# A change to a kernel

A Trainium2 kernel in Tile. Each change is traced through the code before it is run; then its result is given, and at the end why.

## The inputs

From the reference program:

~~~python
D_MODEL = 1024
BATCH = 1
SEQ = 1024
DEPTH = 1
CHUNK = 64
Q_BLOCK = 128
NORM_EPS = 1e-6
MLA_HEADS = 8
MLA_Q_RANK = 384
MLA_KV_RANK = 256
MLA_NOPE = 64
MLA_ROPE = 32
MLA_QK_DIM = MLA_NOPE + MLA_ROPE
MLA_V = 64
ROPE_THETA = 10000.0
FOX_HEADS = 8
FOX_HEAD_DIM = 64
FOX_WIDTH = FOX_HEADS * FOX_HEAD_DIM
SSM_HEADS = 16
SSM_HEAD_DIM = 64
SSM_INNER = SSM_HEADS * SSM_HEAD_DIM
SSM_GROUPS = 2
SSM_STATE = 128
SSM_CONV = 4
SSM_XBC = SSM_INNER + 2 * SSM_GROUPS * SSM_STATE
D_FF = 2816
FFN_CONV = 3
N_BRANCH = 3
MLA_OUT = MLA_HEADS * MLA_V
MLA_IN = MLA_Q_RANK + MLA_KV_RANK + MLA_ROPE
FOX_IN = 3 * FOX_WIDTH + FOX_HEADS
SSM_IN = SSM_INNER + SSM_XBC + SSM_HEADS
GATE_IN = N_BRANCH * D_MODEL
D_IN = MLA_IN + FOX_IN + SSM_IN + GATE_IN
kernel_name = "hybrid_mla_fox_ssd_gated_block"
~~~

The reference program's inputs, by name, type and shape:

~~~text
x: float32 [1, 1024, 1024]
positions: int32 [1, 1024]
norm_mix_g: float32 [1, 1024]
w_in: float32 [1, 1024, 7864]
b_gate: float32 [1, 3072]
mla_q_norm_g: float32 [1, 384]
mla_w_uq: float32 [1, 384, 768]
mla_kv_norm_g: float32 [1, 256]
mla_w_ukv: float32 [1, 256, 1024]
mla_q_gain: float32 [1, 96]
mla_k_gain: float32 [1, 96]
fox_q_gain: float32 [1, 64]
fox_k_gain: float32 [1, 64]
fox_b_f: float32 [1, 8]
ssm_conv_w: float32 [1, 4, 1536]
ssm_conv_b: float32 [1, 1536]
ssm_dt_bias: float32 [1, 16]
ssm_A_log: float32 [1, 16]
ssm_D: float32 [1, 16]
ssm_norm_g: float32 [1, 1024]
w_br_mla: float32 [1, 512, 1024]
w_br_fox: float32 [1, 512, 1024]
w_br_ssm: float32 [1, 1024, 1024]
w_out: float32 [1, 1024, 1024]
norm_ffn_g: float32 [1, 1024]
ffn_w_up: float32 [1, 1024, 5632]
ffn_conv_w: float32 [1, 3, 5632]
ffn_conv_b: float32 [1, 5632]
ffn_w_down: float32 [1, 2816, 1024]
~~~

## The kernel

This version passes the check below. Parts that the changes do not touch are left out, as marked.

~~~python
import math
from contextlib import ExitStack
import numpy as np
import concourse.bass as bass
import concourse.tile as tile
from concourse import mybir
from concourse.masks import make_identity
from concourse._compat import with_exitstack
F32 = mybir.dt.float32
F32R = mybir.dt.float32r
BF16 = mybir.dt.bfloat16
I32 = mybir.dt.int32
# ... lines 13 to 17 left out
P = 128
D = 1024
S = 1024
NT = S // P
# ... lines 22 to 29 left out
NFH = NFF // 2
# ... lines 31 to 33 left out
def block_kernel(ctx: ExitStack, tc: tile.TileContext, x, positions, norm_mix_g, w_in, b_gate,
# ... lines 35 to 57 left out
    q_h, k_h = (scratch([8, 104, S], n) for n in ("q_h", "k_h"))
    q_l, k_l = (scratch([8, 96, S], n) for n in ("q_l", "k_l"))
    fq_h, fk_l = (scratch([8, 64, S], n) for n in ("fq_h", "fk_l"))
    fq_l, fk_h = (scratch([8, 68, S], n) for n in ("fq_l", "fk_h"))
    v_d = scratch([S, 8, P], "v_d")
    fv_d = scratch([S, 8, P], "fv_d")
    z_d = scratch([S, D], "z_d")
    xbc_d = scratch([12, P, S], "xbc_d")
    g_d = [scratch([NK, P, S], f"g_d{b}") for b in range(3)]
    att_d = [scratch([512, S], f"att_d{b}") for b in range(2)]
    cum_d = scratch([P, P], "cum_d")
    ys_d = scratch([NK, P, S], "ys_d")
    x2_d = scratch([NT, P, D], "x2_d")
    act_d = scratch([NFF, P, S], "act_d")
# ... lines 72 to 79 left out
    G.affine_select(out=tri, in_=ones, compare_op=ALU.is_ge, fill=0.0, base=0,
                    pattern=[[1, P]], channel_multiplier=-1)
    strict = const([P, P], F32, "strict")
    G.affine_select(out=strict, in_=ones, compare_op=ALU.is_gt, fill=0.0, base=0,
# ... lines 84 to 86 left out
    G.affine_select(out=mfox, in_=mfox, compare_op=ALU.is_ge, fill=NEG, base=0,
# ... lines 88 to 104 left out
    def split(h, l, src, he=None, le=None):
        he = he or A
        le = le or V
        i = A.activation(h, src, AF.Copy) if he is A else he.tensor_copy(h, src)
# ... lines 109 to 199 left out
    def rope_tables(rp):
# ... lines 201 to 229 left out
        def reduced(n, c):
            k = rround(n, c / TWO_PI)
            r = None
            for pc, p2 in zip(parts(c), CP):
                d = radd(rts(n, pc, 0.0), rts(k, -p2, 0.0))
                r = d if r is None else radd(r, d)
# ... lines 236 to 255 left out
        yield
# ... lines 257 to 259 left out
    def columns(rp):
# ... lines 261 to 278 left out
        yield
# ... lines 280 to 285 left out
        for dst, srcs in ((pc_f1, (ffn_conv_w[:, 0, :], ffn_conv_w[:, 1, :])),
# ... lines 287 to 290 left out
            yield
# ... lines 292 to 307 left out
    with ExitStack() as p0:
# ... lines 309 to 414 left out
        def latent(t):
            for k0, k1 in ((0, 3), (3, 5)):
                pt = tps()
                for k in range(k0, k1):
                    T.transpose(pt[:, k - k0, :], cns[t][:, k * P:(k + 1) * P], ident)
                A.activation(ch[t][:, k0:k1, :], pt[:, 0:k1 - k0, :], AF.Copy)
                V.tensor_sub(cl[t][:, k0:k1, :], pt[:, 0:k1 - k0, :], f32(ch[t][:, k0:k1, :]))
        def part(p, n, wh, wl, t, k0, k1):
            th, tl = tok(hnh, t), tok(hnl, t)
            for k in range(k0, k1):
# ... lines 425 to 427 left out
        def wsteps(pcs):
# ... lines 429 to 432 left out
            for hl, src in pcs:
# ... lines 434 to 436 left out
                if len(raws) > 6:
                    yield
                    one()
            while raws:
                yield
                one()
        def q_mm(t, qn, tag="mm", between=None):
# ... lines 444 to 448 left out
            if between is not None:
# ... lines 450 to 455 left out
        def queries(t, between=None):
            p1s[t] = acc("cq")
            part(p1s[t], 384, w1h, w1l, t, 0, 6)
            if between is not None:
# ... lines 460 to 521 left out
    with ExitStack() as pm:
        fvp = pm.enter_context(TP("fvp", 1))
        mp = pm.enter_context(TP("mp", 2))
# ... lines 525 to 583 left out
        def heads_out(t, src, col, dsts):
            for g in range(2):
# ... lines 586 to 593 left out
                for dst, st in zip(dsts, (sh, sl)):
                    SY.dma_start(dst[4 * g:4 * g + 4, 0:96, t * P:(t + 1) * P].rearrange("h d s -> d h s"), f32(st))
# ... lines 596 to 603 left out
        def pieces(h, l, srcs, shape):
            raws = []
            for i, (hs, ls, src) in enumerate(srcs):
# ... lines 607 to 609 left out
                if i > 0:
                    yield
                    split_here(*raws.pop(0))
            yield
# ... lines 614 to 624 left out
        def values():
            nonlocal step
            i = next(fxv)
            if i == NT:
                for _ in step:
                    pass
                vcols.append(v2)
            fox_values(i)
            next(step, None)
        def first_heads():
            heads_k(0)
            values()
            heads_q(0)
        for t in range(NT):
# ... lines 639 to 648 left out
            if t == 1 or t > 2:
                values()
# ... lines 651 to 655 left out
            if t < 3:
                values()
            if t > 1:
                heads_k(t - 1)
                values()
# ... lines 661 to 666 left out
        units = 0
        def fx_bank():
            return acc("fx", "mv" if units % 3 == 2 else "mm")
        def fx_part(p, t, k0, k1, wh, wl):
            th, tl = tok(hnh, t), tok(hnl, t)
            for k in range(k0, k1):
# ... lines 673 to 675 left out
        for t in range(6):
# ... lines 677 to 680 left out
            units = t
            fx_head.append(fx_bank())
            fx_part(fx_head[t], t, 0, 4, lambda k: w0[0][:, k, :], lambda k: w0[1][:, k, :])
        units = 0
    pmla.close()
    pfl = ctx.enter_context(ExitStack())
    fpl = pfl.enter_context(TP("fill", 2, side="right"))
# ... lines 688 to 691 left out
        w_first.append([fpl.tile([P, 2, 512], F32R, name=uid(n_), tag=n_) for n_ in ("wh", "wl")])
# ... lines 693 to 705 left out
    yv, yn, e, rec, s_, s2, q_, mn = (ft(n) for n in ("yv", "yn", "e", "rec", "s_", "s2", "q_", "mn"))
# ... lines 707 to 711 left out
    V.tensor_mul(s_, e, rec)
    V.tensor_mul(s2, s_, s_)
# ... lines 714 to 716 left out
    V.scalar_tensor_tensor(out=q_, in0=q_, scalar=1.0, in1=s_, op0=ALU.add, op1=ALU.mult)
# ... lines 718 to 724 left out
    def gate_sums():
# ... lines 726 to 728 left out
        yield
# ... lines 730 to 737 left out
        Fh, Fl = (fp.tile([8, S], F32R, name=n, tag=n) for n in ("Fh", "Fl"))
        yield
# ... lines 740 to 746 left out
        for r in range(4):
            for dst, c in ((fq_l, neg), (fk_h, ones[0:8, :])):
                if (dst is fq_l) == (r < 2):
# ... lines 750 to 753 left out
        for dst, half, value in ((q_h, 0, NEG), (k_h, 1, 1.0)):
            rows_ = fp.tile([8, NT, 2, 64], F32, name=uid("mrow"), tag="mrow")
            G.memset(rows_, 0.0)
            G.affine_select(out=rows_[:, :, half, :], in_=rows_[:, :, half, :], compare_op=ALU.not_equal,
                            fill=value, base=0, pattern=[[-1, NT], [0, 64]], channel_multiplier=1)
            pin(SY.dma_start(dst[:, 96:104, :].rearrange("h r s -> r h s"),
                             rows_.rearrange("r t a s -> r (t a s)").unsqueeze(1).to_broadcast([8, 8, S])))
# ... lines 761 to 766 left out
        yield
# ... lines 768 to 777 left out
        yield
# ... lines 779 to 781 left out
        yield
# ... lines 783 to 788 left out
    def down_flush():
        while down_stores:
            down_stores.pop(0)()
    def down_sums(tiles):
# ... lines 793 to 802 left out
        for c, s_ in ((0, s12), (2, s34)):
            down_stores.append(lambda c=c, s_=s_: tc.keep_in_program_order(
                SY.dma_start(wsum_d[k, :, c:c + 2, :], s_)))
    with ExitStack() as px:
# ... lines 807 to 839 left out
        def qk_pair(ps, ss):
# ... lines 841 to 844 left out
            for i, p in enumerate(ps):
# ... lines 846 to 848 left out
                yield qn
        def qk_out(qn, which, t):
# ... lines 851 to 858 left out
            for dst, st in zip(((fq_h, fq_l), (fk_h, fk_l))[which], (sh, sl)):
                dv_ = dst.rearrange("(a b) d s -> b d a s", b=2)
                for b in range(2):
                    SY.dma_start(dv_[b, 0:64, :, t * P:(t + 1) * P], f32(st[64 * b:64 * b + 64, :, :]))
# ... lines 863 to 867 left out
        for n, (which, c0) in enumerate(chunks):
            wh, wl = getter(w, n, 0), getter(w, n, 1)
            w = []
            for t in range(NT):
                if units in DOWN_FOX:
                    down_sums([fpl.tile([P, 2, 512], F32, name=uid("ws"), tag="t4", bufs=4) for _ in range(4)])
                elif units == DOWN_FOX[-1] + 3:
# ... lines 875 to 879 left out
                p = fx_head[t] if units < 6 else fx_bank()
                fx_part(p, t, 4 if units < 6 else 0, NK, wh, wl)
                units += 1
# ... lines 883 to 895 left out
                if units >= 8:
# ... lines 897 to 905 left out
    def load_w(pool, src, nk=NK, behind=None):
# ... lines 907 to 911 left out
        if behind is not None:
# ... lines 913 to 922 left out
    def run_until(us):
        while queue:
            h = min(queue, key=lambda e: e[0])
            if h[0] > us:
                return
            queue.remove(h)
            h[2]()
    def force(h):
        if h is not None and any(e is h for e in queue):
            run_until(h[0])
    class Ring:
        def __init__(self, pool, shape, dt, tag, bufs):
            self.a = (pool, shape, dt, tag, bufs)
            self.last = []
        def get(self):
            pool, shape, dt, tag, bufs = self.a
            if len(self.last) >= bufs:
                force(self.last[-bufs][0])
            self.last.append([None])
            return pool.tile(shape, dt, name=uid(tag), tag=tag, bufs=bufs), self.last[-1]
    f_t4 = Ring(fpl, [P, S], F32, "t4", 4)
    f_wr, f_wh, f_wl = (Ring(fpl, [P, NK, P], d, n, 2) for n, d in (("wr", F32), ("wh", F32R), ("wl", F32R)))
    f_ps = [Ring(psf, [P, 512], F32, "mm", 1)]
# ... lines 946 to 959 left out
    def conv_done(j, u, ul, t0):
# ... lines 961 to 975 left out
        for d in (1, 2, 3):
            for c0, c1 in ((512, S), (d, 512)):
                step(2.0, tap(d, c0, c1))
        for c0, c1 in ((0, 512), (512, S)):
            step(1.6, lambda c0=c0, c1=c1: pin(A.activation(u[:, c0:c1], a[:, c0:c1], AF.Tanh)))
        step(1.1, out(0, 512))
        al[0] = step(1.0, out(512, S))
        ul[0] = step(0.0, lambda: SY.dma_start(xbc_d[j], u))
    gate_behind = [None]
    def gate_tanh(o, i, b):
        t = A.activation(o, i, AF.Tanh, bias=b, scale=0.5)
        if gate_behind[0] is not None:
            behind_(t, gate_behind[0])
    def all_fill():
        conv = [("c", j, C_XBC + j * P) for j in range(12)]
        gates = [(b, j, C_G + b * D + j * P) for b in (1, 0, 2) for j in range(NK)]
        blocks = [e for n in range(12) for e in (conv[n], gates[n])] + gates[12:]
        nxt = fill_load(blocks[0][2], True)
        for n, (kind, j, c0) in enumerate(blocks):
            wh, wl, rl = nxt
            if n + 1 < len(blocks):
                nxt = fill_load(blocks[n + 1][2], n == 0)
            force(rl[0])
            u, ul = f_t4.get()
            for half in range(2):
                f_half[0] += 1
                ps, pl = f_ps[f_half[0] % len(f_ps)].get()
                hs = slice(512 * half, 512 * half + 512)
                for k in range(NK):
                    for i, (a, b) in enumerate(((wh, hnh), (wh, hnl), (wl, hnh))):
                        T.matmul(ps, a[:, k, :], b[half][:, k, :], start=(k == 0 and i == 0),
                                 stop=(k == NK - 1 and i == 2))
                    if (k + 1) % grain[0] == 0 and k < NK - 1:
                        yield 0.65 * grain[0]
                if kind == "c":
                    fn = lambda ps=ps, hs=hs, u=u: A.activation(u[:, hs], ps, AF.Copy)
                else:
                    fn = lambda ps=ps, hs=hs, u=u, r=8 * kind + j: gate_tanh(u[:, hs], ps, pc_g[:, r:r + 1])
                wait = 50.0 if n == len(blocks) - 1 and half == 1 else 0.0
                pl[0] = later(wait + 1.4, fn)
                if half == 1:
                    if kind == "c":
                        conv_done(j, u, ul, 2.2)
                    else:
                        ul[0] = later(wait + 2.0, lambda u=u, g=g_d[kind][j]: SY.dma_start(g, u))
                t_h = clk[0]
                yield 0.65 * grain[0]
                for _ in range(4):
                    if len(f_ps) == 1 and clk[0] - t_h < 1.5 + 0.65 * grain[0]:
                        yield 0.0
    grain = [2]
    fill = all_fill()
    owed = [0.0]
    def advance(gen):
        c = next(gen, None)
        if c is not None:
            clk[0] += c
            run_until(clk[0])
        return c
    held, tp_next = [], []
    def flush():
        while held:
            held.pop(0)()
    def prog(e):
        return e[3] + (1.0 - e[3]) * e[2] / e[1]
    def merge(streams, fill_us):
        st = [[e[0], max(e[1], 0.01), 0.0, e[2] if len(e) > 2 else 0.0] for e in streams]
        owed[0] += fill_us
        if owed[0] > 0.65:
            st.append([fill, owed[0], 0.0, 0.0])
        while st:
            s_ = min(st, key=prog)
            if s_[0] is fill and s_[2] >= s_[1] - 0.65:
                owed[0] -= s_[2]
                st.remove(s_)
                continue
            if held:
                v = [e for e in st if e[0] in tp_next]
                if v and prog(v[0]) <= prog(s_) + 0.15:
                    s_ = v[0]
                else:
                    flush()
            c = advance(s_[0])
            if c == 0.0:
                rest = [e for e in st if e is not s_ and not (e[0] is fill and e[2] >= e[1] - 0.65)]
                if rest:
                    s_ = min(rest, key=prog)
                    c = advance(s_[0])
            if c is None:
# ... lines 1065 to 1070 stand in the diff
        o = Head()
        o.br, o.h = br, h
        if (8 * br + h) % 2 == 0:
            t = [e[:, i, :] for e in (w0p.tile([P, 2, S], F32R, name=uid(n), tag=n) for n in ("w0h", "w0l"))
                 for i in range(2)]
        else:
            t = [pool.tile([P, S], F32R, name=uid(n), tag=n, bufs=1) for n in ("qk0", "qk1", "qk2", "qk3")]
        if br == 0:
            parts = ((0, 0, k_h), (1, 0, k_l), (2, 0, q_h), (3, 0, q_l))
            kh, kl, qh, ql = (e[0:96] for e in t)
            o.passes = ((t[2][0:104], t[0][0:104]), (qh, kl), (ql, kh))
        else:
            parts = ((0, 0, fk_h), (1, 0, fk_h[:, 0:64, :]), (1, 64, fk_l), (2, 0, fq_h), (2, 64, fq_h), (3, 0, fq_l))
            o.passes = ((t[2], t[1]), (t[3][0:68], t[0][0:68]))
        for i, r, src in parts:
            n = src.shape[1]
            SY.dma_start(f32(t[i][r:r + n, :]), src[h])
        return o
    def load_values(pool, o):
        o.vv = pool.tile([P, NT, P], F32R, name=uid("vv"), tag="vv")
        SY.dma_start(f32(o.vv), (v_d, fv_d)[o.br].rearrange("(t p) h c -> p t h c", p=P)[:, :, o.h, :])
    def row_chunks(i):
        n = i + 1
        if n <= 4:
            return [(0, n * P)]
        c = (n + 1) // 2 if n < 8 else 4
        return [(0, c * P), (c * P, n * P)]
    def score_row(o, i, pn):
        flush()
        n = i + 1
        chunks = row_chunks(i)
        p_, _ = a_pm.get()
        nmx, _ = a_nmx.get()
        rs, rl = a_rs.get()
        qs = slice(i * P, i * P + P)
        ps, pl = a_s.get()
        z = 512 - chunks[0][1] if len(chunks) == 2 else 0
        row = ps[:, z:z + n * P]
        for ci, (a, b) in enumerate(chunks):
            w = max(b - a, 256)
            last = ci == len(chunks) - 1
            for i_, (q_, k_) in enumerate(o.passes):
                T.matmul(ps[:, z + a:z + a + w], q_[:, qs], k_[:, a:a + w], start=i_ == 0,
                         stop=(o.br == 0 or not last) and i_ == len(o.passes) - 1)
            c = len(o.passes) * w / 2400
            if not last:
                yield c
        pn.append((p_, rl))
        def finish(t0=0.0):
            if o.br == 1:
                T.matmul(row[:, n * P - P:n * P], identb, mfox, start=False, stop=True)
            later(t0 + 0.15, lambda: V.reduce_max(nmx[:, 0:1], row, axis=AX, negate=True))
            t1 = t0 + 0.4 + 0.135 * n
            pl[0] = later(t1, lambda: A.activation(p_[:, 0:n * P], row, AF.Exp, bias=nmx[:, 0:1],
                                                   accum_out=rs[:, 0:1]))
            def norm():
                V.reciprocal(rs[:, 1:2], rs[:, 0:1])
                G.tensor_scalar(p_[:, 0:n * P], p_[:, 0:n * P], rs[:, 1:2], 0.0, op0=ALU.mult, op1=ALU.add)
            rl[0] = later(t1 + 0.6 + 0.11 * n, norm)
        if o.br == 0:
            finish(c)
            yield c
        else:
            held.append(finish)
            yield c + 0.05
    def scores(o, jp, pn):
        for i in (2 * jp, 2 * jp + 1):
            yield from score_row(o, i, pn)
    def values(o, jp, pn, me):
        po = o_acc[:, jp % 2, :]
        def pv(kp, th, tl):
            full = kp < jp
            k0, k1 = 2 * kp, 2 * kp + 1
            T.matmul(po, o.vv[:, k0, :], th[:, 0:256], start=kp == 0, stop=False)
            if full:
                T.matmul(po, o.vv[:, k1, :], th[:, 256:512], start=False, stop=False)
                T.matmul(po, o.vv[:, k1, :], tl[:, 256:512], start=False, stop=False)
            else:
                T.matmul(po[0:64, 128:256], o.vv[:, k1, 0:64], th[:, 256:384], start=False, stop=False)
                T.matmul(po[0:64, 128:256], o.vv[:, k1, 64:128], th[:, 256:384], start=False, stop=False)
                T.matmul(po[0:64, 128:256], o.vv[:, k1, 0:64], tl[:, 256:384], start=False, stop=False)
            T.matmul(po, o.vv[:, k0, :], tl[:, 0:256], start=False, stop=not full)
        def done():
            o1, l1 = a_o1.get()
            o2, l2 = a_o2.get()
            later(0.5, lambda: A.activation(o1, po[64:128, :], AF.Copy))
            t_done[0] = clk[0]
            def fin():
                V.tensor_add(o2, po[0:64, :], o1)
                SY.dma_start(att_d[o.br][o.h * 64:o.h * 64 + 64, jp * 256:jp * 256 + 256], o2)
            l1[0] = l2[0] = o_last[jp % 2] = later(0.9, fin)
        flush()
        for _, rl in pn:
            force(rl[0])
        for k0 in range(0, jp + 1, 2):
            flush()
            tp_next.clear()
            cs = 0.0
            for kp in range(k0, min(k0 + 2, jp + 1)):
                pt, pl = a_tp.get()
                off = 0
                for k in (2 * kp, 2 * kp + 1):
                    for qi in ((0, 1) if k <= 2 * jp else (1,)):
                        T.transpose(pt[:, off:off + P], pn[qi][0][:, k * P:k * P + P], ident)
                        off += P
                th, _ = a_th.get()
                tl, _ = a_tl.get()
                cs += 0.11 * off / P
                later(cs + 0.05, lambda th=th, pt=pt, off=off: A.activation(th[:, :off], pt[:, :off], AF.Copy))
# ... lines 1180 to 1191 stand in the diff
    pend = []
    o_last = [None, None]
    t_done = [0.0]
    def run_pv():
        pv, kp, th, tl, pl, jp, done = pend.pop(0)
        force(pl[0])
        if kp == 0:
            force(o_last[jp % 2])
        pv(kp, th, tl)
        if done is not None:
            done()
    def cost_s(jp, n=3):
# ... lines 1204 to 1215 stand in the diff
        a_o2 = Ring(atp, [64, 256], F32, "o2", 4)
        a_s = Ring(psp, [P, S], F32, "s", 2)
        a_tp = Ring(psp, [P, 512], F32, "tp", 2)
        o_acc = psp.tile([P, 2, 256], F32, name="o", tag="o")
# ... lines 1220 to 1248 stand in the diff
                clk[0] += 0.44
                run_until(clk[0])
            run_until(clk[0] + 3.0)
    pw0.close()
    f_ps.append(Ring(psg.enter_context(TP("psfill2", 1, space=PSUM)), [P, 512], F32, "mm", 1))
    scaled = [None]
    ys_stores = []
    pfr = ExitStack()
    frp = pfr.enter_context(TP("frp", 1, side="right"))
    with ExitStack() as ps__:
        pool = ps__.enter_context(TP("ssp", 2))
        psp = ps__.enter_context(TP("pss", 1, space=PSUM))
        Db = bcast(ssm_D[0], 16, "Db", pool)
        def load_rows(o, c):
            o.row = pool.tile([P, 16, P], F32, name=uid("row"), tag="row")
            for g in range(2):
                SY.dma_start(o.row[:, 8 * g:8 * g + 8, :],
                             cum_d[16 * c + 8 * g:16 * c + 8 * g + 8, :].partition_broadcast(P))
        def load_bc(o, c):
            o.bc = pool.tile([P, 4, P], F32, name=uid("bc"), tag="bc", bufs=3)
            SY.dma_start(o.bc, xbc_d[8:12, :, c * P:c * P + P].rearrange("j p s -> p j s"))
        def load_xs(o, c):
            o.xs, _ = f_t4.get()
            o.xs = o.xs.rearrange("p (j s) -> p j s", j=8)
            SY.dma_start(o.xs, xbc_d[0:8, :, c * P:c * P + P].rearrange("j p s -> p j s"))
        def hb(t, c, hs=slice(0, 16)):
            return t[:, c, hs].unsqueeze(2).to_broadcast([P, hs.stop - hs.start, 64])
        def ssd_a(o, c):
            if c + 1 < NT:
                load_bc(obj[c + 1], c + 1)
                load_rows(obj[c + 1], c + 1)
            xT = pool.tile([P, D], F32, name=uid("xT"), tag="xT", bufs=1)
            for g in range(2):
                pt = psp.tile([P, 512], F32, name=uid("stp"), tag="tp", bufs=2)
                for j in range(4):
                    T.transpose(pt[:, j * P:j * P + P], o.xs[:, 4 * g + j, :], ident)
                A.activation(xT[:, 512 * g:512 * g + 512], pt, AF.Copy)
                yield 0.44
            yield 0.0
            if c + 1 < NT:
                load_xs(obj[c + 1], c + 1)
            o.bT = [pool.tile([P, 2, P], F32R, name=uid(n), tag=n) for n in ("bTh", "bTl")]
            o.c_ = [pool.tile([P, 2, P], F32R, name=uid(n), tag=n) for n in ("Ch", "Cl")]
            cbm = pool.tile([P, 2, P], F32, name=uid("cbm"), tag="cbm")
            pt = psp.tile([P, 4, P], F32, name=uid("stp"), tag="tp", bufs=2)
            for g in range(2):
                T.transpose(pt[:, g, :], o.bc[:, g, :], ident)
            for g in range(2):
                T.matmul(pt[:, 2 + g, :], o.bc[:, g, :], o.bc[:, 2 + g, :], start=True, stop=True)
            split(*o.bT, pt[:, 0:2, :])
            split(*o.c_, o.bc[:, 2:4, :])
            V.tensor_mul(cbm, pt[:, 2:4, :], tri.unsqueeze(1).to_broadcast([P, 2, P]))
            xv = xT.rearrange("p (h d) -> p h d", d=64)
            o.xd = pool.tile([P, 16, 64], F32, name=uid("xd"), tag="xd")
            V.tensor_mul(o.xd, xv, hb(dt, c))
            o.xdd = [pool.tile([P, 16, 64], F32R, name=uid(n), tag=n, bufs=1) for n in ("xddh", "xddl")]
            xdd = pool.tile([P, 16, 64], F32, name=uid("xdd"), tag="xdd", bufs=1)
            if c + 1 < NT:
                G.tensor_mul(xdd, xv, hb(dend, c))
            o.y = pool.tile([P, 16, 64], F32, name=uid("y"), tag="y", bufs=3)
            G.tensor_mul(o.y, xv, Db.unsqueeze(2).to_broadcast([P, 16, 64]))
            yield 0.65
            o.E = []
            for q in range(4):
                E = pool.tile([P, 4, P], F32, name=uid("E"), tag="E", bufs=4)
                for hh in range(4):
                    h = 4 * q + hh
                    A.activation(E[:, hh, :], o.row[:, h, :], AF.Relu, scale=-1.0, bias=cumc[:, c, h:h + 1])
                A.activation(E, E, AF.Exp, scale=-1.0)
                V.tensor_mul(E, E, cbm[:, q // 2:q // 2 + 1, :].to_broadcast([P, 4, P]))
                o.E.append(E)
                if q == 1 and c + 1 < NT:
                    split(*o.xdd, xdd)
                yield 0.0
        def state3(ps, a, g, b, hs):
            for i, (a_, b_) in enumerate(((a[0], b[0]), (a[0], b[1]), (a[1], b[0]))):
                T.matmul(ps, a_[:, g, :], b_[:, hs, :], start=i == 0, stop=i == 2)
        def ssd_b(o, c, prev):
            zt, _ = f_t4.get()
            SY.dma_start(zt, z_d[c * P:c * P + P, :])
            st = lambda n: psp.tile([P, 512], F32, name=uid(n), tag="st", bufs=2)
            if c + 1 < NT:
                o.hst = pool.tile([P, 16, 64], F32, name=uid("hst"), tag="hst")
                for g in range(2):
                    hs = slice(8 * g, 8 * g + 8)
                    ps_ = st("pst")
                    state3(ps_, o.bT, g, o.xdd, hs)
                    psv = ps_.rearrange("p (h d) -> p h d", d=64)
                    if prev is None:
# ... lines 1338 to 1341 left out
                yield 1.38
            for q in range(4):
                if q % 2 == 0:
                    py = psp.tile([P, 8, 64], F32, name=uid("py"), tag="py", bufs=2)
# ... lines 1346 to 1351 left out
                yield 0.9
                if q == 1 and prev is not None:
                    for g in range(2):
                        hs = slice(8 * g, 8 * g + 8)
                        po = st("pof")
# ... lines 1357 to 1360 left out
                    yield 1.38
# ... lines 1362 to 1375 left out
        def ssd_c(o, c):
            yf = o.y.rearrange("p h d -> p (h d)")
            for g in range(2):
# ... lines 1379 to 1382 left out
                yield 0.44
                if g == 0 and c + 1 < NT:
                    yield 0.0
            ys_stores.append(SY.dma_start(ys_d[:, :, c * P:c * P + P].rearrange("j p s -> p j s"), o.yT))
        with tc.manual_schedule(engines={mybir.EngineType.PE}):
# ... lines 1388 to 1391 left out
            merge([], 6.0)
            grain[0] = 4
            for c in range(NT + 2):
                st = []
                if c < NT:
                    st.append((ssd_a(obj[c], c), 1.6))
                if 0 <= c - 2 < NT:
                    st.append((ssd_c(obj[c - 2], c - 2), *((0.88, 0.6) if c <= NT else (8.0, 0.2))))
                if 0 <= c - 1 < NT:
                    st.append((ssd_b(obj[c - 1], c - 1, obj.get(c - 2)), 6.4, 0.05))
                merge(st, FILL_SSD[c])
            for _ in range(4):
                if advance(fill) is None:
                    break
    mix.close()
    with ExitStack() as pe_:
# ... lines 1408 to 1411 left out
        merged = [mgs[j // 2].tile([P, S], F32, name=f"mg{j}", tag=f"mg{j}") for j in range(NK)]
        while advance(fill) is not None:
            pass
        mh, ml = alloc_hn()
        def ops_tile(i):
            return [mps[i // 4].tile([P, S], F32R, name=uid(n), tag=f"{n}{i}") for n in ("ah", "al")]
# ... lines 1418 to 1440 left out
        for b, wsrc, nk in ((1, w_br_fox, 4), (0, w_br_mla, 4), (2, w_br_ssm, 8)):
# ... lines 1442 to 1444 left out
            for k in range(nk):
# ... lines 1446 to 1451 left out
                else:
                    raw = fpl.tile([P, S], F32, name=uid("ar"), tag="t4", bufs=4)
# ... lines 1454 to 1469 left out
            for j in range(NK):
# ... lines 1471 to 1481 left out
                g = fpl.tile([P, S], F32, name=uid("gl"), tag="t4", bufs=4)
# ... lines 1483 to 1487 left out
                for half, k0, k1 in parts:
                    hs = slice(512 * half, 512 * half + 512)
                    for k in range(k0, k1):
# ... lines 1491 to 1551 left out
    def two_homes(t):
        flat = t.rearrange("p k s -> p (k s)")
        return [flat[:, S * h:S * h + S].rearrange("p (k c) -> p k c", k=NK) for h in range(2)]
    def halves(raw, n=NK, behind=None):
# ... lines 1556 to 1560 left out
        if behind is not None:
            behind_(i, behind)
        return h, l
    def product(ps, hl, k0, rh, rl, first=True):
        n = 0
        for k in range(4):
            h, l = hl[0][:, k0 + k, :], hl[1][:, k0 + k, :]
# ... lines 1568 to 1603 left out
    units = [(t, nh) for nh in range(2) for t in range(3)] + [(t, nh) for t in range(3, NT) for nh in range(2)]
    head = [psp.tile([P, 512], F32, name=uid("wo"), tag="up", bufs=6) for _ in range(3)]
    def wo_part(p, t, nh, k0, k1):
        th, tl = tok(mh, t), tok(ml, t)
        for k in range(k0, k1):
# ... lines 1609 to 1612 left out
    for t, nh in units:
# ... lines 1614 to 1639 left out
    def rows(t, k0):
        return [t[:, k0 + k, :] for k in range(4)]
# ... lines 1642 to 1661 left out
    def first_copy(n):
        c_ = upb.tile([P, S], F32, name=uid("cg"), tag="cg", bufs=FIRST)
# ... lines 1664 to 1704 left out
    for n, i in enumerate(pairs):
# ... lines 1706 to 1709 left out
        else:
            hA = halves(ri, behind=e5_last if n == FIRST + 1 else None)
            cg = upb.tile([P, S], F32, name=uid("cg"), tag="cg", bufs=FIRST)
# ... lines 1713 to 1752 left out
        cv = fpl.tile([P, S], F32, name=uid("cv"), tag="t4", bufs=4)
# ... lines 1754 to 1760 left out
        def fir(j, c, other=None):
            a = fpl.tile([P, S], F32, name=uid("fa"), tag="t4", bufs=4)
            f_ = A.activation(a, c, AF.Identity, bias=pc_f2[:, 44 + j:45 + j], scale=pc_f2[:, j:j + 1])
            if other is not None:
                behind_(f_, other)
            for d in (1, 2):
                w = pc_f1[:, 44 * (2 - d) + j:44 * (2 - d) + j + 1]
                V.scalar_tensor_tensor(out=a[:, d:], in0=c[:, :S - d], scalar=w, in1=a[:, d:],
# ... lines 1769 to 1771 left out
        def gate(i=i, ag=ag, cv=cv, other=None):
            av = fir(i + NFF, cv, other)
            s_i = A.activation(ag, ag, AF.Silu)
            if other is not None:
# ... lines 1776 to 1790 left out
    EARLY, LAST = 3, 3
# ... lines 1792 to 1794 left out
    def load_step(n):
        name, k = steps[n // NFH], n % NFH
        early = n < EARLY
        if early:
            h, l = (e.rearrange("p k s -> p (k s)") for e in whl())
            raw = fpl.tile([P, S], F32, name=uid("dr"), tag="wr" if n < 2 else "t4", bufs=2 if n < 2 else 4)
        else:
            h, l = (dr[0].tile([P, S], F32R, name=uid("dr"), tag=t, bufs=5) for t in ("dh", "dl"))
            raw = dr[0].tile([P, S + 512], F32, name=uid("dr"), tag="dr", bufs=5)
        x0, w0, *x1 = (raw[:, 512 * i:512 * i + 512] for i in range(2 if early else 3))
        src = raw[:, 0:S]
        if name == "P5":
            kept[k] = sp[0].tile([P, S], F32, name=uid("sk"), tag=f"sk{k}")
# ... lines 1808 to 1849 left out
    for pi, name in enumerate(steps):
# ... lines 1851 to 1856 left out
        for k in range(NFH):
# ... lines 1858 to 1865 left out
            if pi == len(steps) - 1 and NFH - LAST <= k:
                if k < NFH - 1:
                    continue
                todo = [(m, j) for m in range(4) for j in range(NFH - LAST, NFH)]
            else:
                todo = [(m, k) for m in range(4)]
            for m, j in todo:
# ... lines 1873 to 1905 left out
def kernel(**inputs):
    import concourse.bacc as _bacc
    import concourse.tile as _tile
    from concourse import mybir as _mybir
    from concourse.bass_utils import run_bass_kernel_spmd as _run
# ... lines 1911 to 1923 left out
~~~

## The check

Each version is built for the chip and then run in the instruction-level simulator with its race detector on. The run must end, and the outputs must be finite and agree with the reference within bounds. A version can fail by a data race, a semaphore race, a deadlock, NaN or inf, wrong values, a read of memory that it has not written, or a refusal by the build. The simulator fills memory that was never written with NaN and refuses most reads of bytes that still belong to an earlier tile. Tile gives a tile its slot at its first write; tiles of one tag take their slots in the order in which the code first writes them, while other ready work may be reordered; a deadlock over slots is found when the kernel is built.

## Change 1, to the kernel above

~~~diff
--- before.py
+++ after.py
@@ -1065,6 +1065,26 @@
                 st.remove(s_)
             else:
                 s_[2] += c
+    def weave(streams):
+        st = [[g, lead, per] for g, lead, per in streams]
+        while any(e[0] is not fill for e in st):
+            s_ = min(st, key=lambda e: e[1])
+            if held:
+                v = [e for e in st if e[0] in tp_next]
+                if v and v[0][1] <= s_[1] + 0.04:
+                    s_ = v[0]
+                else:
+                    flush()
+            c = advance(s_[0])
+            if c == 0.0:
+                rest = [e for e in st if e is not s_]
+                if rest:
+                    s_ = min(rest, key=lambda e: e[1])
+                    c = advance(s_[0])
+            if c is None:
+                st.remove(s_)
+            else:
+                s_[1] += c / s_[2]()
     class Head:
         pass
     def load_head(pool, br, h):
@@ -1180,12 +1200,14 @@
                 pl[0] = later(cs + 0.6, lambda th=th, tl=tl, pt=pt, off=off: V.tensor_sub(
                     tl[:, :off], pt[:, :off], f32(th[:, :off])))
                 pend.append((pv, kp, th, tl, pl, jp, done if kp == jp else None))
+            if len(pend) <= PVLAG:
+                tp_next.append(me[0])
             yield cs
             while len(pend) > PVLAG:
                 if pend[0][1] == 0 and clk[0] - t_done[0] < 1.0:
                     yield 0.0
                 run_pv()
-                if len(pend) <= PVLAG and k0 + 2 <= jp:
+                if len(pend) <= PVLAG:
                     tp_next.append(me[0])
                 yield 0.44
     PVLAG = 2
@@ -1204,12 +1226,13 @@
         return sum(n * max(b - a, 256) / 2400 for i in (2 * jp, 2 * jp + 1) for a, b in row_chunks(i)) + 0.1
     def cost_v(jp):
         return 0.88 * jp + 0.33 + 0.39
-    FILL_ATT = 1.08
+    FILL_HEAD = (12.8, 15.0)
+    LAG = 0.62
     FILL_SSD = [11.3] * 8 + [12.0, 24.5]
     with ExitStack() as pt__:
         atp = pt__.enter_context(TP("atp", 2))
         psp = pt__.enter_context(TP("psa", 1, space=PSUM))
-        a_pm = Ring(atp, [P, S], F32, "pm", 6)
+        a_pm = Ring(atp, [P, S], F32, "pm", 8)
         a_nmx, a_rs = (Ring(atp, [P, 4], F32, n, 4) for n in ("nmx", "rs"))
         a_th, a_tl = (Ring(atp, [P, 512], F32R, n, PVLAG + 2) for n in ("pth", "ptl"))
         a_o1 = Ring(atp, [64, 256], F32, "o1", 1)
@@ -1220,29 +1243,33 @@
         with tc.manual_schedule(engines={mybir.EngineType.PE}):
             names = [(br, h) for br in range(2) for h in range(8)]
             merge([], 5.0)
-            units = [(n, jp) for n in range(16) for jp in range(4)]
             heads = {0: load_head(atp, *names[0])}
             load_values(atp, heads[0])
-            done = []
-            for n in range(len(units) + 2):
-                st, share = [], 0.0
-                if n < len(units):
-                    hn_, jp = units[n]
-                    if jp == 0 and hn_ + 1 < 16:
-                        heads[hn_ + 1] = load_head(atp, *names[hn_ + 1])
-                    if jp == 3 and hn_ + 1 < 16:
-                        load_values(atp, heads[hn_ + 1])
-                    pn = []
-                    done.append((heads[hn_], jp, pn))
-                    share += cost_s(jp)
-                    st.append((scores(heads[hn_], jp, pn), cost_s(jp, len(heads[hn_].passes))))
-                if n >= 2:
-                    share += cost_v(done[n - 2][1])
-                    me = []
-                    me.append(values(*done[n - 2], me))
-                    tp_next[:] = me
-                    st.append((me[0], cost_v(done[n - 2][1])))
-                merge(st, FILL_ATT * share)
+            todo = []
+            at = [0, 0]
+            def all_scores():
+                for n in range(16):
+                    at[0] = n // 8
+                    for jp in range(4):
+                        if jp == 0 and n + 1 < 16:
+                            heads[n + 1] = load_head(atp, *names[n + 1])
+                        if jp == 3 and n + 1 < 16:
+                            load_values(atp, heads[n + 1])
+                        pn = []
+                        todo.append((heads[n], jp, pn))
+                        yield from scores(heads[n], jp, pn)
+            me = []
+            def all_values():
+                for n in range(64):
+                    at[1] = n // 32
+                    while n >= len(todo) or len(todo[n][2]) < 2:
+                        yield 0.0
+                    yield from values(*todo[n], me)
+            me.append(all_values())
+            tp_next[:] = me
+            scores_ = lambda: sum(cost_s(jp, 3 - at[0]) - 0.1 for jp in range(4))
+            values_ = lambda: sum(cost_v(jp) for jp in range(4))
+            weave([(all_scores(), 0.0, scores_), (me[0], LAG, values_), (fill, 0.0, lambda: FILL_HEAD[at[1]])])
             flush()
             while pend:
                 run_pv()
~~~

### Trace

1. The diff, hunk by hunk.
- `weave` is added: a merge of streams by virtual time. It drives `held`, `tp_next` and `advance`.
- `values` now appends `me[0]` to `tp_next` after the transposes and after each late `run_pv`.
- `FILL_ATT` becomes `FILL_HEAD = (12.8, 15.0)` and `LAG = 0.62`. Tag `pm` goes from 6 to 8 slots of 4 KiB.
- The unit loop becomes `all_scores`, `all_values` and one `weave` with `fill`.

2. Can `weave` spin or misuse a name? `all_values` yields 0.0 while `len(todo[n][2]) < 2`. Then `rest` holds the other streams and the least of them advances. `me` is filled by `me.append(all_values())` before any advance, so `me[0]` exists. A finished stream returns None and is removed. The loop stops once only `fill` is left.

3. Is a held br=1 row used before its finish? `pn.append((p_, rl))` precedes `held.append(finish)`, so `len` can reach 2 with the finish held. `values` begins with `flush()` and then `force(rl[0])`; that sets `rl[0]` and issues the Exp and `norm`. Closed.

4. Lead of scores over values, against 8 `pm` slots. Score cost per br=0 head is 0.64+1.12+1.76+2.40 = 5.92, exactly `scores_`, so one head is 1.0 virtual. Values yield 0.88*jp+0.77 per unit, 8.36 per head against 8.16, so 1.0245 virtual. Two `run_pv` calls remain pending, a credit of 0.88/8.16 = 0.108.
- The lead starts near 0.51 head and reaches about 0.71 at head 8.
- Worst place: values in jp=3. Its last transposes are emitted near 0.80 of a head, with scores then at about 1.51. Rows of units 3, 0, 1, 2 are live, which is 8 rows. The next jp=3 row starts at 1.595.
- Eight slots hold, and the two `a_s` slots give slack before a PE cycle could form. In br=1 a score head costs 3.947+8*0.05 = 4.347, or 1.101 virtual, so the lead shrinks.

5. Other slots. `load_head` for n+1 comes when scores of n begin; the same-parity tiles belonged to n-1, whose score matmuls are already issued. `load_values` for n+1 at jp=3 reuses the `vv` of n-1; the remaining PV matmuls of n-1 come earlier on PE than anything reading the new tile. `o_acc` keeps `force(o_last[jp % 2])` in `run_pv`, and `pend` is still first in, first out. Space grows by 8 KiB per partition; the total cannot be formed from printed lines.

6. The removed merges also paced `fill`, which stores `xbc_d`. Before the change, fill received 5 + 1.08*16*(6.32+8.16) = about 255 us by the end of attention.
- A block is 16 k-steps of 0.65, so 10.4 us.
- `blocks` interleaves conv and gates, so conv 11 is at index 22 and ends at 23*10.4 = 239.2. Its `conv_done` runs before the last 1.3 yield, at 237.9 consumed.
- Margin before the change: about 17 us of fill, which is some 30 us of `clk` since all streams advance it.

7. Fill now. `merge([], 5.0)` takes four steps of 1.3, which is 5.2. `at[1]` becomes 1 when values reach unit 32, at 0.62 + 8*1.0245 - 0.108 = 8.71 virtual; fill has by then 8.71*12.8 = 111.5. Scores end at 8 + 8*1.101 = 16.81. Values end near 0.62 + 132.88/8.16 = 16.90; their waits add 0. From 8.71 to 16.90 at 15.0 is 123. The total is about 240 us, perhaps a step more. So `conv_done(11)` happens near virtual 16.79, almost at the end of attention.

8. When is the store of row 11 issued? `conv_done(j, u, ul, 2.2)` queues six taps of 2.0, two tanh of 1.6, then 1.1 and 1.0, and only then `SY.dma_start(xbc_d[j], u)`. If `step` accumulates its first argument, the store stands at least about 19.5 us of `clk` after the call. The body of `step` is left out.

9. When is it read? After `conv_done(11)` come at most a few us of the weave, then two `run_pv` at 0.44, then `run_until(clk[0] + 3.0)`, then `merge([], 6.0)`. That is about 15 us after `conv_done(11)`. Next `ssd_a(obj[0], 0)` begins with `load_bc(obj[1], 1)`, which reads `xbc_d[8:12]`, row 11 included. Chunk 0's load is no later than that.

10. Could something force the store first? The `f_t4` ring forces the entry four gets back; after the `u` of conv 11 there are too few gets (gate 11's `u`, the `xs` of chunk 0, and possibly an accumulator) before that load. Four left-out lines precede `merge([], 6.0)`; they could drain the queue, though `obj` and the chunk 0 loads must come from somewhere there. No printed line forces it.

11. Consequence: a load placed in program order before its store has no RAW edge to it. It takes row 11 as it was, never written, hence NaN in the simulator. Row 11 is part of C for group 1; NaN would pass through `Ch`/`Cl` and the CB matmul into y.

12. Weighing. Lead, slots, held rows and PSUM groups close. The weak place is the smaller fill share: `xbc_d[11]` appears to be loaded about 4 us of trace time before its store is issued. This is fixed at trace time, so it would hold on every schedule; the doubt is the left-out `step` and the four lines. The forecast is NaN from the unwritten `xbc_d` row.

Verdict before the run: it produces NaN or inf (chance of passing: 42 in 100).

### Result

The version produced NaN or inf.

~~~text
NonfiniteError: xbc_d_81 has 16384 nan elements, 25%
~~~

## Trying a fix

Step 11, with the timing of steps 7 to 9, found this fault. The 16384 NaN elements, 25% of what is read, are one of the four rows in the 65536-element `load_bc` slice of `xbc_d_81`, matching `xbc_d[11]`. The repair must issue all 12 stores before any such load.

~~~diff
--- before.py
+++ after.py
@@ -981,5 +981,6 @@
         step(1.1, out(0, 512))
         al[0] = step(1.0, out(512, S))
-        ul[0] = step(0.0, lambda: SY.dma_start(xbc_d[j], u))
+        ul[0] = step(0.0, lambda: xbc_stores.append(SY.dma_start(xbc_d[j], u)))
+    xbc_stores = []
     gate_behind = [None]
     def gate_tanh(o, i, b):
@@ -1276,4 +1277,6 @@
                 clk[0] += 0.44
                 run_until(clk[0])
+            while len(xbc_stores) < 12:
+                advance(fill)
             run_until(clk[0] + 3.0)
     pw0.close()
~~~

The loop advances `fill` until all twelve stores are issued, so every later `load_bc` and `load_xs` has its edge. It stands inside the manual PE schedule and before the left-out lines that likely load chunk 0. By the trace's estimate fill ends near 260 us, close to the 255 us of the passing version, and adds no space. The remaining risk is a second fault in attention slots or ordering, or in left-out code, that the NaN hid. Chance of passing: 84 in 100.

The patched version passed the check.

The run confirms that tracing every `xbc_d` store before the loads removes the NaN; the patched version was not run on a chip. That the row is 11 rests on the traced timing, and the place of chunk 0's load on left-out lines, as the try says. The patch cures the fault. The added `fill` steps follow the attention streams. Stores to `g_d` are queued likewise; their drain is not printed.

## Why change 1 failed

The deciding rule comes from dependency tracking: a read traced before the write has no edge to it. Before the change nothing but pacing protected these lines: about 255 of fill against the 237.9 that conv 11 needs, and room for its queued steps. No line waited for the last store. On a chip the load would also precede the store and take stale DRAM: real harm, not run.

The trace in hindsight. The forecast was right; steps 7, 8 and 11 decided it.

Step 9's "about 15 us" is false: `run_until(clk[0] + 3.0)` does not move `clk`, and `merge([], 6.0)` owes 5.8 and stops at 5.2. With about 2.5 for the end of the weave and 0.88 for two `run_pv`, the gap is about 9. Step 12's "about 4 us" is therefore at least about 11.

Steps 8 and 10 rested on left-out lines: the body of `step` and four lines before `merge([], 6.0)`. The result settles that nothing there stores the row in time. Step 11 followed NaN into y; the message stops at the load. The patched version passes with the lead, the slots and both rates of the change kept, which fits the trace's closing of those points under this check.

To carry over. When a change repaces a background stream that fills a DRAM scratch, add up the stream's budget and the delay of its queued stores, and check that the last store is traced before the first load that reads it.
